# A change to a kernel

A Trainium2 kernel in raw Bass. Each change is traced through the code before it is run; then its result is given, and at the end why.

## The inputs

From the reference program:

~~~python
D_MODEL = 1024
BATCH = 1
SEQ = 1024
DEPTH = 1
MIX_WIDTH = D_MODEL
ATTN_HEAD_DIM = 64
ATTN_WIDTH = MIX_WIDTH // 2
ATTN_HEADS = ATTN_WIDTH // ATTN_HEAD_DIM
ATTN_KV_HEADS = ATTN_HEADS // 4
ATTN_KV_WIDTH = ATTN_KV_HEADS * ATTN_HEAD_DIM
WINDOW = 128
ATTN_BLOCK = 128
HGRN_KEY_DIM = 128
HGRN_WIDTH = MIX_WIDTH - ATTN_WIDTH
HGRN_HEADS = HGRN_WIDTH // HGRN_KEY_DIM
HGRN_VAL_DIM = HGRN_WIDTH // HGRN_HEADS
HGRN_KEY_WIDTH = HGRN_HEADS * HGRN_KEY_DIM
CHUNK = 64
IN_SPLITS = (ATTN_WIDTH, ATTN_KV_WIDTH, ATTN_KV_WIDTH, HGRN_KEY_WIDTH, HGRN_KEY_WIDTH, HGRN_WIDTH, HGRN_WIDTH)
IN_COLS = sum(IN_SPLITS)
IN_OFFSETS = tuple(int(s) for s in np.cumsum(IN_SPLITS)[:-1])
D_FF = ((8 * D_MODEL) // 3 + 255) // 256 * 256
CONV_WIDTH = 3
N_MOD = 6
EPS = 1e-6
POOL_WIDTH = D_MODEL // 2
POOL_WINDOWS = (2, 4, 8, 16)
N_POOL_GROUPS = len(POOL_WINDOWS)
POOL_GROUP_DIM = POOL_WIDTH // N_POOL_GROUPS
DIFF_HEAD_DIM = 64
N_DIFF_HEADS = D_MODEL // (4 * DIFF_HEAD_DIM)
def setup_inputs(seed=0):
    out = dict(first_inputs(seed))
    for name, value in second_inputs(seed + 1).items():
        if name != "x":
            out[name + "_2"] = value
    return out
def setup_inputs(seed=0):
    import zlib
    import numpy as np
    out = dict(_drawn_inputs(seed))
    spreads = {}
    factors = {'mix_norm_g': 3.098,
     'attn_sinks': 64.0,
     'attn_out_g': 9.968,
     'hgrn_lb_logits': 6.619,
     'hgrn_out_g': 5.482,
     'ffn_norm_g': 3.048,
     'conv_b': 8.0,
     'lam_q1_2': 5.934,
     'lam_k1_2': 5.034,
     'lam_q2_2': 64.0,
     'lam_k2_2': 64.0}
    for name, (base, spread) in spreads.items():
        noise = np.random.default_rng([zlib.crc32(name.encode()), seed]).standard_normal(out[name].shape)
        drawn = base * np.exp(spread * noise) if base else spread * noise
        out[name] = jnp.asarray(drawn.astype(out[name].dtype))
    for name, factor in factors.items():
        out[name] = (out[name] * factor).astype(out[name].dtype)
    return out
~~~

## The kernel

This version passes the check below. Parts that the changes do not touch are left out, as marked.

~~~python
import numpy as np
import concourse.bass as bass
from concourse import mybir
from concourse.alu_op_type import AluOpType as ALU
F32 = mybir.dt.float32
F32R = mybir.dt.float32r
U32 = mybir.dt.uint32
ACT = mybir.ActivationFunctionType
AX = mybir.AxisListType
P = 128
D = 1024
T = 1024
KD = D // P
NB = T // P
HALF = 512
FF = 2816
FT = FF // P
FG = FT // 2
EPS = 1e-6
# ... lines 20 to 22 left out
LEVELS = 7
# ... lines 24 to 29 left out
T_F, T_Q, T_I, T_G, T_QA, T_KA, T_VA = 0, 4, 8, 12, 16, 20, 21
# ... lines 31 to 33 left out
M_SHIFT, M_SCALE, M_GATE, M_SHIFT_F, M_SCALE_F, M_GATE_F = (8 * n for n in range(6))
ADA_CHUNK = 512
ADA_FIRST = 4
# ... lines 37 to 42 stand in the diff
for _name, _width in (("c", 8), ("ada_b", 48), ("mix_g", 8), ("b_in", 22), ("attn_g", 4), ("lb0", 4), ("lb1", 4),
                      ("hgrn_g", 4), ("ffn_g", 8), ("cw0", FT), ("cw1", FT), ("cw2", FT), ("cb", FT), ("final_g", 8),
                      ("pool_scale", 4), ("subln", 1), ("pre_g", 8), ("post_g", 8), ("fpre_g", 8), ("fpost_g", 8)):
# ... lines 46 to 48 left out
C_IDENT, C_AMASK, C_LMASK, C_DIST = 0, 128, 384, 384 + LEVELS * 64
# ... lines 50 to 53 left out
U_POOL = U_FFN1 + 6 * FG
# ... lines 55 to 61 left out
UNITS = U_FFN2 + 6 * FG
UPTO = {1: U_OUT, 2: U_OUT, 3: U_OUT, 4: U_FFN1, 5: U_POOL, 6: U_KV, 7: U_BR_B, 8: U_FFN2}
def build(nc, wstream, x_t, ada, cols_d, const_d, sinks_d, lams_d, pool_mix, x_spill, out, upto=99):
# ... lines 65 to 72 left out
    def small(name, n):
        nonlocal o
        t = at(name, [P, n], F32, o)
        o += -(-4 * n // 32) * 32
        return t
# ... lines 78 to 81 left out
    ones = small("ones", 1)
    eps = small("eps", 1)
    warm = small("warm", 1)
    cond = small("cond", 8)
    mod = small("mod", 48)
    gain_m = small("gain_m", 8)
    gain_f = small("gain_f", 8)
    lb = small("lb", 4)
    one_minus_lb = small("one_minus_lb", 4)
# ... lines 91 to 101 stand in the diff
    hg_part = small("hg_part", 8)
    hg_rms = small("hg_rms", 32)
    hg_rinv = small("hg_rinv", 32)
# ... lines 105 to 144 left out
    ada_acc4 = wk("ada_acc4", [P, ADA_FIRST, ADA_CHUNK], F32, 4)
    sq = [wk(f"sq{s}", [P, T], F32, 64 + 4 * s) for s in range(2)]
    sq_sum = wk("sq_sum", [P, T], F32, 0)
    sg = [wk(f"sg{s}", [P, T], F32, 4 + 4 * s) for s in range(2)]
    sg_sum = wk("sg_sum", [P, T], F32, 12)
    y_acc = wk("y_acc", [P, KD, T], F32, 4)
# ... lines 151 to 173 left out
    y2 = xk("y2", [P, KD, T], F32, 48)
    post_t = [wk(f"post_t{s}", [P, T], F32, 8 + 4 * s) for s in range(2)]
    mix_t = [wk(f"mix_t{s}", [P, T], F32, 64 + 4 * s) for s in range(2)]
    ps = [nc.alloc_psum_tensor(f"ps{s}", [P, T], F32) for s in range(4)]
    ident = const[:, C_IDENT:C_IDENT + P]
    def score_bank(n):
        return ps[(3, 0)[n // 2 % 2]][:, (n % 2) * HALF:(n % 2 + 1) * HALF]
    def col(name, n=0, w=1):
        return cols[:, COLS[name][0] + n:COLS[name][0] + n + w]
    def colv(name):
        return cols[:, COLS[name][0]:COLS[name][0] + COLS[name][1]].rearrange("p (n a) -> p n a", a=1)
    def half(t, h):
        return t[:, h * HALF:(h + 1) * HALF]
    def sem(name):
        return nc.alloc_semaphore(name)
    class Chain:
# ... lines 190 to 193 left out
        def step(self, ins):
            ins.then_inc(self.s, 1)
            self.n += 1
        def wait(self, back=0):
            self.eng.wait_ge(self.s, self.value() - back if back else self.value())
# ... lines 199 to 207 left out
    x_ready = [sem(f"x_ready{j}") for j in range(2)]
    ada_first_ready = [sem(f"ada_first_ready{j}") for j in range(ADA_FIRST)]
    cond_ready, ones_ready, eps_ready = sem("cond_ready"), sem("ones_ready"), sem("eps_ready")
# ... lines 211 to 218 stand in the diff
    f_ready, g_ready, hg_act = sem("f_ready"), sem("g_ready"), sem("hg_act")
    hg_k, hg_b, hg_d, hg_qe, hg_e, hg_qem, hg_kem, hg_p = (
        sem(n) for n in ("hg_k", "hg_b", "hg_d", "hg_qe", "hg_e", "hg_qem", "hg_kem", "hg_p"))
    hg_vs, hg_vt, hg_v, hg_kt, hg_ktok, hg_kv, hg_ss, hg_s, hg_cp, hg_dg, hg_dc, hg_o, hg_sq = (
        sem(n) for n in ("hg_vs", "hg_vt", "hg_v", "hg_kt", "hg_ktok", "hg_kv", "hg_ss", "hg_s", "hg_cp", "hg_dg",
                         "hg_dc", "hg_o", "hg_sq"))
# ... lines 225 to 227 left out
        sem(n) for n in ("at_q", "at_s", "at_m", "at_e", "at_t", "at_pt", "at_o", "at_done"))
    at_sq, at_on, at_ot = sem("at_sq"), sem("at_on"), sem("at_ot")
    mixed_hi, mixed_ready = sem("mixed_hi"), sem("mixed_ready")
    x_back = sem("x_back")
# ... lines 232 to 238 stand in the diff
    ba_full, ba_free = sem("ba_full"), sem("ba_free")
    gate_full, gate_tanh, gate_used = sem("gate_full"), sem("gate_tanh"), sem("gate_used")
    q_free, kv_free = sem("q_free"), sem("kv_free")
    vd_t, vd_ready, df_qs, df_s, df_m, df_ex, df_a, df_t, df_atr, df_pv, df_oc = (
        sem(n) for n in ("vd_t", "vd_ready", "df_qs", "df_s", "df_m", "df_ex", "df_a", "df_t", "df_atr",
                         "df_pv", "df_oc"))
# ... lines 245 to 247 left out
    o2_free, x_back2, post_scaled, post_even, post_odd, tile_sums = (
        sem(n) for n in ("o2_free", "x_back2", "post_scaled", "post_even", "post_odd", "tile_sums"))
# ... lines 250 to 279 left out
            for s in range(2):
                load_unit(2 * i + s, s)
# ... lines 282 to 290 stand in the diff
                else:
                    pool.wait_ge(added, count + k)
                    pool.tensor_tensor(total[:, :], total[:, :], src[k % 2][:, :], ALU.add).then_inc(added, 1)
        add_squares(sq, sq_sum, sq_ready, sq_added, 0)
        pool.wait_ge(ones_ready, 1)
        def split(u, s, i, first=False):
# ... lines 297 to 299 left out
            pool.tensor_tensor(w_hi[s][:, :], raw[s][:, :], ones[:, :].broadcast_to([P, 1024]),
# ... lines 301 to 309 left out
        with pool.Fori(0, HEADS) as h:
# ... lines 311 to 313 left out
            pool.tensor_tensor(d_s[0].rearrange("p (c t) -> p c t", c=NB), b3[:, :, P - 1:P].broadcast_to([P, NB, P]),
                               b3, ALU.subtract).then_inc(hg_d, 1)
            for lv in range(LEVELS - 1):
                m = P >> (lv + 1)
                dst = d_s[(lv + 1) % 2].rearrange("p (b a m) -> p b a m", a=2, m=m)
                b4 = b_c.rearrange("p (b a m) -> p b a m", a=2, m=m)
                mid = b4[:, :, 0, m - 1:m].broadcast_to([P, T // (2 * m), m])
                pool.wait_ge(hg_e, 7 * h + (lv + 1))
                pool.tensor_tensor(dst[:, :, 0, :], mid, b4[:, :, 0, :], ALU.subtract)
                pool.tensor_tensor(dst[:, :, 1, :], b4[:, :, 1, :], mid, ALU.subtract).then_inc(hg_d, 1)
# ... lines 324 to 326 left out
        for g in range(HEADS):
            o_g = xw[:, T_QA + g, :].rearrange("p (n f) -> p n f", n=NB)
            pool.tensor_tensor(o_g, o_g, at_rinv[:, :].rearrange("p (n a) -> p n a", a=1).broadcast_to([P, NB, P]),
# ... lines 330 to 342 left out
        def post_odd_tiles(m, tmp):
            for k in range(1, KD, 2):
                pool.wait_ge(post_scaled, KD * m + k + 1)
                pool.tensor_tensor(x[:, k, :], x[:, k, :], tmp[k % 2][:, :], ALU.add).then_inc(post_odd, 1)
# ... lines 347 to 350 left out
    def _(pe):
# ... lines 352 to 368 left out
        def first_pair(u0, hi, lo, ready, count, dst=(ps[0], ps[1])):
            lead = 2
            pe.wait_ge(w_split, 2 * u0 + 2)
            for n in range(KD + lead):
                for s, k in ((0, n), (1, n - lead)):
                    if not 0 <= k < KD:
                        continue
                    if s == 0:
                        pe.wait_ge(ready, count + k + 1)
                    elif k == 0:
                        pe.wait_ge(w_split, 2 * u0 + 4)
                    mm = unit_tile(dst[s], s, 1, k * P, hi, lo, first_k=k, start=(k == 0), stop=(k == KD - 1))
                    if k == KD - 1:
                        mm.then_inc(unit_done, 1)
        def unit_half(dst, s, hf, hi, lo):
            sl = slice(hf * HALF, (hf + 1) * HALF)
            for k in range(KD):
                wsl = slice(k * P, (k + 1) * P)
                pe.matmul(dst, w_hi[s][:, wsl], hi[:, k, sl], start=(k == 0), stop=False)
                pe.matmul(dst, w_hi[s][:, wsl], lo[:, k, sl], start=False, stop=False)
                mm = pe.matmul(dst, w_lo[s][:, wsl], hi[:, k, sl], start=False, stop=(k == KD - 1))
# ... lines 390 to 393 left out
        def branch(u0, hi, lo, full, free):
            with pe.Fori(0, 2) as i:
                for s in range(2):
                    pe.wait_ge(w_split, 2 * (2 * i + (u0 + s)) + 2)
# ... lines 398 to 417 stand in the diff
            return mm
        pe.wait_ge(ones_ready, 1)
        pe.wait_ge(const_ready, 16)
        norm(0)
# ... lines 422 to 428 stand in the diff
            pe.wait_ge(ada_rest_acc, j + 1)
            for n in range(4):
# ... lines 431 to 443 stand in the diff
                pe.wait_ge(w_split, 4 * n + (2 * (U_IN + ATTN_UNITS + f // 2) + 2))
            pe.wait_ge(fill_used, 4 * n + (f + 1))
            mm = unit_half(half(ps[3], 1), f // 2, f % 2, h_hi, h_lo)
            mm.then_inc(unit_done if f % 2 else fill_full, 1)
        def window(n, first=False, with_ada=False):
            kcs = (1,) if first else (0, 1)
            def turn(j):
                pe.wait_ge(at_e, 2 * n + (j + 1))
                pe.wait_ge(at_pt, 2 * n + (j + 1))
                for kc in kcs:
                    for g in range(HEADS):
                        mm = pe.transpose(ps[2][:, (kc * HEADS + g) * P:(kc * HEADS + g + 1) * P],
                                          at_p[j][:, g * 256 + kc * P:g * 256 + (kc + 1) * P], ident)
# ... lines 457 to 503 left out
        with pe.Fori(0, HEADS) as h:
# ... lines 505 to 508 left out
            for n, lv in enumerate(LEVEL_ORDER):
# ... lines 510 to 515 left out
                src = p_s[lv % 3] if lv < LEVELS - 1 else p_next
# ... lines 517 to 519 left out
                bank = score_bank(n)
# ... lines 521 to 561 left out
        gemm(KD, U_OUT, h_hi, h_lo, out_free, first=1)
        norm(1)
        if upto < 5:
            return
        def ffn_phase(f, u0, hready):
# ... lines 567 to 569 left out
            def down(i, unit):
                pe.wait_ge(f["act_ready"], 2 * i)
                for n in range(KD):
# ... lines 573 to 575 left out
                    if n >= 2:
                        pe.wait_ge(f["dn_free"], 8 * i + (n - 9))
# ... lines 578 to 582 left out
            with pe.Fori(1, FG) as i:
# ... lines 584 to 586 left out
                down(i, 6 * i + u0)
                for k in range(2):
                    pe.wait_ge(f["dn_free"], 8 * i + (k - 1))
# ... lines 590 to 602 stand in the diff
        gemm(4, U_POOL, h_hi, h_lo, pl_free, first=1)
        gemm(4, U_Q, h_hi, h_lo, q_free)
        pe.wait_ge(pl_w, 16)
        for g in range(4):
            pe.wait_ge(pl_pooled, g + 1)
            pe.wait_ge(pl_ready, g - 1) if g >= 2 else None
            for h in range(2):
                mm = pe.matmul(half(ps[2 + g % 2], h), pool_w[:, g, :], half(pool_d[:, g, :], h), start=True,
# ... lines 611 to 633 left out
        def gate_half(h, i):
# ... lines 635 to 638 left out
            mm = unit_half(half(ps[3], 1), s, hf, h_hi, h_lo)
            mm.then_inc(unit_done if hf else gate_full, 1)
        with pe.Fori(0, HEADS) as h:
            diff_scores(h, 0)
            gate_half(h, 0)
            for i in range(NB):
                pe.wait_ge(df_a, NB * h + (i + 1))
                for kc in range(i + 1):
                    mm = pe.transpose(ps[2][:, kc * P:(kc + 1) * P], df_e[0][:, kc * P:(kc + 1) * P], ident)
# ... lines 648 to 665 left out
        branch(U_BR_B, do_hi, do_lo, bb_full, bb_free)
        first_pair(U_OUT2, h_hi, h_lo, mx_ready, 0, dst=(ps[2], ps[3]))
        gemm(KD, U_OUT2, h_hi, h_lo, o2_free, first=1)
# ... lines 669 to 677 stand in the diff
        norm(6)
    @block.scalar
    def _(act):
        chain = Chain(act, act_chain)
        def root_table():
            act.wait_ge(eps_ready, 1)
            act.activation(warm[:, :], eps[:, :], ACT.Sqrt)
        def squares(n, src, ready, gain=None):
            root_table()
# ... lines 687 to 702 stand in the diff
                act.activation(h_hi[:, k, :], sq[k % 2][:, :], ACT.Identity,
                               bias=(mod[:, shift + k:shift + k + 1] if shift is not None else 0.0)).then_inc(nrm_hi, 1)
        act.dma_start(const[:, :], const_d).then_inc(const_ready, 16)
# ... lines 706 to 708 left out
        act.activation(cond[:, :], col("c", 0, 8), ACT.Silu).then_inc(cond_ready, 1)
        act.wait_ge(eps_ready, 1)
        norm(0, x, lambda k: act.wait_ge(x_ready[k // 4], 16))
        act.wait_ge(mod_first, 1)
        norm_split(0, M_SHIFT)
# ... lines 714 to 717 left out
        for s, t in enumerate((T_VA, T_KA)):
            act.wait_ge(unit_done, U_IN + s + 1)
            act.activation(xw[:, t, :], ps[s][:, :], ACT.Identity, bias=col("b_in", t)).then_inc(in_free, 1)
        with act.Fori(1, ATTN_UNITS // 2) as i:
            for s in range(2):
                act.wait_ge(unit_done, 2 * i + (U_IN + s + 1))
                act.wait_ge(cols_ready, 16)
                act.activation(xw[:, 2 * i + (T_QA + s - 2), :], ps[s][:, :], ACT.Identity,
                               bias=colv("b_in")[:, 2 * i + (T_QA + s - 2), :]).then_inc(in_free, 1)
# ... lines 727 to 729 left out
        def window(n, first=False):
            lo = P if first else 0
            def exps(j):
                act.wait_ge(at_m, 2 * n + (j + 1))
                for g in range(HEADS):
                    part = at_p[j][:, g * 256 + lo:(g + 1) * 256]
                    act.activation(part, part, ACT.Exp, bias=at_neg[:, 4 * j + g:4 * j + g + 1],
# ... lines 737 to 741 left out
            def filled(f):
# ... lines 743 to 748 left out
                act.activation(xw[:, 2 * n + s, hf * HALF:(hf + 1) * HALF], half(ps[3], 1), ACT.Identity,
                               bias=colv("b_in")[:, 2 * n + s, :]).then_inc(fill_used, 1)
# ... lines 751 to 765 left out
        for h in range(HEADS):
            act.activation(xw[:, T_F + h, :], xw[:, T_F + h, :], ACT.Identity, scale=one_minus_lb[:, h:h + 1],
                           bias=lb[:, h:h + 1]).then_inc(hg_act, 1)
# ... lines 769 to 831 left out
        act.activation(hg_rms[:, :], hg_ssq[:, :], ACT.Sqrt, bias=eps[:, :], scale=1.0 / P).then_inc(hg_root, 1)
        act.activation(at_rms[:, :], at_ssq[:, :], ACT.Sqrt, bias=eps[:, :], scale=1.0 / (4 * P)).then_inc(hg_root, 1)
        for h in range(HEADS):
# ... lines 835 to 837 left out
            act.activation(h_hi[:, 2 * h + 1, :], ps[2 + h % 2][:, :], ACT.Copy, scale=col("attn_g", h)).then_inc(mixed_hi, 1)
        if upto < 4:
            return
        norm(1, x, lambda k: act.wait_ge(out_free, 2 + k + 1))
        norm_split(1, M_SHIFT_F)
        if upto < 5:
            return
        def ffn_phase(f, conv, u0):
            def tile(i, t, tail=False):
                act.wait_ge(unit_done, u0 + 2 * t + 1 if tail else 6 * i + (u0 + 4 * t - 1))
                if conv:
                    act.wait_ge(cols_ready, 16)
                    act.activation(conv_u[:, :], ps[2 * t][:, :], ACT.Identity, scale=colv("cw2")[:, 2 * i + t, :],
                                   bias=colv("cb")[:, 2 * i + t, :]).then_inc(f["conv0"], 1)
# ... lines 852 to 860 left out
                tile(0, t, tail=True)
            with act.Fori(1, FG) as i:
# ... lines 863 to 871 stand in the diff
        act.wait_ge(fin_x, KD)
        act.dma_start(x_spill, x).then_inc(spilled, 16)
# ... lines 874 to 882 left out
        with act.Fori(0, 2) as i:
            for s in range(2):
                act.wait_ge(unit_done, 2 * i + (U_Q + s + 1))
                act.wait_ge(spilled, 16)
                act.activation(qo[:, 2 * i + s, :], ps[s][:, :], ACT.Copy, scale=DH ** -0.5).then_inc(q_free, 1)
        for g in range(4):
            act.wait_ge(pl_mixed, g + 1)
            act.activation(br_hi[:, g, :], ps[2 + g % 2][:, :], ACT.Copy, scale=col("pool_scale", g)).then_inc(pl_hi, 1)
        act.wait_ge(q_free, 2 + 4)
        act.sem_inc(ba_free, 2)
        with act.Fori(0, KD // 2) as i:
            for s in range(2):
# ... lines 895 to 899 left out
                act.activation(gated[:, 2 * i + s, :], ps[s][:, :], ACT.Copy, scale=0.5).then_inc(ba_free, 1)
# ... lines 901 to 905 left out
        for base_t, dst in ((0, df_kv[:, :, 0, :]), (4, vt)):
            with act.Fori(0, 2) as i:
                for s in range(2):
                    act.wait_ge(unit_done, 2 * i + (U_KV + base_t + s + 1))
                    act.wait_ge(pl_pooled, 4)
                    act.activation(dst[:, 2 * i + s, :], ps[s][:, :], ACT.Copy).then_inc(kv_free, 1)
# ... lines 912 to 916 left out
        with act.Fori(0, HEADS) as h:
            act.activation(df_k[:, :], df_kv[:, h, 0, :], ACT.Copy)
            act.activation(df_q[:, 0, :], qo[:, h, 0:P], ACT.Copy).then_inc(df_qs, 1)
            for i in range(NB):
                nk = (i + 1) * P
                act.wait_ge(df_m, NB * h + (i + 1))
                for c in range(2):
                    ins = act.activation(df_e[c][:, 0:nk], df_e[c][:, 0:nk], ACT.Exp, bias=df_neg[:, c:c + 1],
# ... lines 925 to 933 left out
                act.activation(gate_t[i % 2][:, :], half(ps[3], 1), ACT.Tanh, scale=0.5).then_inc(gate_tanh, 1)
# ... lines 935 to 944 left out
        act.activation(df_rms[:, :], df_ssq[:, :], ACT.Sqrt, bias=eps[:, :], scale=1.0 / P).then_inc(df_root, 1)
# ... lines 946 to 948 left out
        for h in range(HEADS):
            act.wait_ge(df_ot, h + 1)
            act.activation(do_hi[:, h, :], ps[h][:, :], ACT.Copy, scale=subln8[:, :]).then_inc(do_hi_ready, 1)
# ... lines 952 to 957 left out
        def out2_tile(k):
            act.wait_ge(unit_done, U_OUT2 + k + 1)
            act.activation(y2[:, k, :], ps[k % 2 if k >= 2 else 2 + k][:, :], ACT.Copy).then_inc(o2_free, 1)
            act.wait_ge(o2_free, 2 + k + 1)
        norm(4, y2, out2_tile)
        root_table()
        for k in range(KD):
            act.wait_ge(post_odd if k % 2 else post_even, k // 2 + 1)
# ... lines 966 to 973 stand in the diff
        ffn_phase(ffn[1], False, U_FFN2)
        norm(6, y_acc, lambda k: act.wait_ge(ffn[1]["dn_free"], 8 * (FG - 1) + k + 1))
# ... lines 976 to 980 left out
    def _(dve):
        chain = Chain(dve, dve_chain)
        def add_square(n, k):
            m = KD * SQ_RUN[n]
            dve.wait_ge(sq_ready, m + k + 1)
# ... lines 986 to 1000 stand in the diff
                    ins = dve.tensor_tensor(h_lo[:, k, :], sq[k % 2][:, :], h_hi[:, k, :].bitcast(F32), ALU.subtract)
                else:
                    ins = dve.scalar_tensor_tensor(h_lo[:, k, :], sq[k % 2][:, :], mod[:, shift + k:shift + k + 1],
                                                   h_hi[:, k, :].bitcast(F32), ALU.add, ALU.subtract)
                ins.then_inc(h_ready, 1)
            for k in range(KD):
# ... lines 1007 to 1014 stand in the diff
            w = ADA_CHUNK // 2
            for k in range(KD):
                for hh in range(2):
                    sl = slice(hh * w, (hh + 1) * w)
                    if k == 0:
                        ins = dve.tensor_scalar(dst[:, sl], src[:, k, sl], cond[:, 0:1], None, ALU.mult)
                    else:
                        chain.wait(1)
                        ins = dve.scalar_tensor_tensor(dst[:, sl], src[:, k, sl], cond[:, k:k + 1], dst[:, sl],
                                                       ALU.mult, ALU.add)
                    if inc is not None and k == KD - 1 and hh == 1:
                        ins.then_inc(inc, 1)
                    else:
                        chain.step(ins)
        dve.wait_ge(cols_ready, 16)
        dve.wait_ge(cond_ready, 1)
        for j in range(ADA_FIRST):
# ... lines 1032 to 1045 stand in the diff
                                            ALU.add, lam_s[:, 0:1]))
        dve.tensor_tensor_reduce(lams[:, 128:192], lams[:, 128:192], lams[:, 192:256], 1.0, 0.0, ALU.mult,
                                 ALU.add, lam_s[:, 1:2]).then_inc(lam_ready, 1)
        dve.wait_ge(lam_exp, 2)
        chain.step(dve.tensor_scalar(one_minus_lb[:, :], lb[:, :], -1.0, 1.0, ALU.mult, ALU.add))
        chain.step(dve.tensor_tensor(neg_lam[:, :], lam_s[:, 3:4], lam_s[:, 2:3], ALU.subtract))
        chain.step(dve.tensor_scalar(subln8[:, :], col("subln"), 1.0 - LAMBDA_INIT, None, ALU.mult))
        chain.wait()
        chain.step(dve.tensor_scalar(neg_lam[:, :], neg_lam[:, :], -LAMBDA_INIT, None, ALU.add))
        mod_v = mod[:, 16:48].rearrange("p (j n) -> p j n", n=4)
        ada_b_v = col("ada_b", 16, 32).rearrange("p (j n) -> p j n", n=4)
# ... lines 1057 to 1060 left out
        def ada_mod(j):
            dve.wait_ge(ada_rest_sum, j + 1)
            dve.tensor_tensor(mod_v[:, j, :], ps[3][:, HALF:HALF + 4], ada_b_v[:, j, :], ALU.add).then_inc(mod_rest, 1)
# ... lines 1064 to 1078 left out
        def window(n, first=False, with_ada=False, last=False):
# ... lines 1080 to 1083 left out
            for j in range(2):
# ... lines 1085 to 1088 left out
                chain.wait()
                chain.step(dve.tensor_reduce(at_max[:, hd], p_v[j][:, :, lo:], AX.X, ALU.max))
                chain.wait()
                chain.step(dve.tensor_tensor(at_max[:, hd], at_max[:, hd], sinks[:, hd], ALU.max))
                chain.wait()
# ... lines 1094 to 1102 left out
            for j in range(2):
# ... lines 1104 to 1106 left out
                chain.wait()
                chain.step(dve.reciprocal(at_rec[:, hd], at_sum[:, hd]))
                chain.wait()
# ... lines 1110 to 1137 left out
        chain.wait(1)
        chain.step(dve.memset(resets.rearrange("p (c t) -> p c t", c=NB)[:, :, 0:1], 0.0))
        chain.wait()
        dve.wait_ge(f_ready, HEADS)
        lmask = const[:, C_LMASK:C_LMASK + LEVELS * 64].bitcast(U32).rearrange("p (l t) -> p l t", l=LEVELS)
        def copy_scores(h, n):
# ... lines 1144 to 1152 left out
            dst = s_t.rearrange("p (c b a m) -> p c b a m", c=NB, a=2, m=m)[:, :, :, 1, :]
            msk = lmask[:, lv, :].rearrange("p (a b m) -> p a b m", a=1, m=m).broadcast_to([P, NB, P // (2 * m), m])
            dat = score_bank(n).rearrange("p (c b m) -> p c b m", c=NB, m=m)
            dve.copy_predicated(dst, msk, dat).then_inc(hg_cp, 1)
# ... lines 1157 to 1163 left out
        def state_step(h, c):
# ... lines 1165 to 1168 left out
            chain.wait()
            ins = dve.scalar_tensor_tensor(state[:, (c + 1) * P:(c + 2) * P], state[:, c * P:(c + 1) * P],
# ... lines 1171 to 1177 left out
        def decays(h, ahead=0):
            dve.tensor_tensor_scan(b_c, resets, xw[:, (T_LN + ahead) + h, :], 0.0, ALU.mult, ALU.add).then_inc(hg_b, 1)
        def hgrn_head(h, last=False):
            dve.tensor_scalar(k_f, xw[:, T_F + h, :], -1.0, 1.0, ALU.mult, ALU.add).then_inc(hg_k, 1)
# ... lines 1182 to 1224 left out
        dve.reciprocal(hg_rinv[:, :], hg_rms[:, :]).then_inc(hg_inv, 1)
        dve.reciprocal(at_rinv[:, :], at_rms[:, :]).then_inc(hg_inv, 1)
        dve.wait_ge(hg_inv, 1)
        dve.wait_ge(hg_sq, HEADS + 1)
        def hg_gate(h):
            dve.wait_ge(hg_ot, h + 1)
            dve.wait_ge(hg_act, 3 + HEADS)
            dve.scalar_tensor_tensor(xw[:, T_G + h, :], ps[h % 2][:, :], col("hgrn_g", h), xw[:, T_G + h, :], ALU.mult,
                                     ALU.mult).then_inc(hg_done, 1)
        def mixed_low(h):
# ... lines 1235 to 1238 left out
            dve.scalar_tensor_tensor(h_lo[:, 2 * h + 1, :], ps[2 + h % 2][:, :], col("attn_g", h),
                                     h_hi[:, 2 * h + 1, :].bitcast(F32), ALU.mult, ALU.subtract).then_inc(mixed_ready, 1)
        for h in range(HEADS):
            dve.tensor_tensor(hb[:, 12 + h, :].rearrange("p (c t) -> p c t", c=NB),
                              xw[:, T_I + h, :].rearrange("p (c t) -> p c t", c=NB),
                              hg_rinv[:, 8 * h:8 * h + 8].rearrange("p (c a) -> p c a", a=1).broadcast_to([P, NB, P]),
# ... lines 1245 to 1256 left out
        gate_m = mod[:, M_GATE:M_GATE + 8]
        gate_f = mod[:, M_GATE_F:M_GATE_F + 8]
        dve.sem_inc(out_free, 2)
        for n in range(KD):
            dve.wait_ge(unit_done, U_OUT + n + 1)
            dve.scalar_tensor_tensor(x[:, n, :], ps[n % 2][:, :], gate_m[:, n:n + 1], x[:, n, :],
                                     ALU.mult, ALU.add).then_inc(out_free, 1)
# ... lines 1264 to 1270 stand in the diff
            def product(i, t, first=False):
                u, v = ps[2 * t], ps[2 * t + 1]
                if conv:
                    dve.wait_ge(f["conv0"], 2 * i + (t + 1))
                    chain.step(dve.scalar_tensor_tensor(conv_u[:, 1:], u[:, 0:T - 1], colv("cw1")[:, 2 * i + t, :],
                                                        conv_u[:, 1:], ALU.mult, ALU.add))
                    chain.wait()
                    dve.scalar_tensor_tensor(conv_u[:, 2:], u[:, 0:T - 2], colv("cw0")[:, 2 * i + t, :],
                                             conv_u[:, 2:], ALU.mult, ALU.add).then_inc(f["conv"], 1)
# ... lines 1280 to 1288 left out
            def down(i, unit, last=False):
                for n in range(KD):
# ... lines 1291 to 1294 left out
                    residual(n, ps[2 + n % 2]).then_inc(f["dn_free"], 1)
                    if last and n:
                        add_square(last_norm, n - 1)
# ... lines 1298 to 1301 left out
            with dve.Fori(1, FG) as i:
# ... lines 1303 to 1308 left out
                chain.leave(FG - 1)
            down(FG, u0 + 6 * FG - 2, last=True)
# ... lines 1311 to 1331 stand in the diff
        if upto < 6:
            return
        dve.wait_ge(pl_free, 2 + 4)
        for g, w in enumerate(WINDOWS):
            p = pool_p[:, g, :]
            src = p
            if g:
                dve.wait_ge(pl_pooled, g)
            for r in range(g + 1):
                sh = 1 << r
                dst = pool_s[r % 2]
                chain.wait()
                dve.tensor_copy(dst[:, 0:sh], src[:, 0:sh])
                chain.step(dve.tensor_tensor(dst[:, sh:], src[:, sh:], src[:, 0:T - sh], ALU.add))
                src = dst
            chain.wait()
            edge = pool_s[(g + 1) % 2][:, 0:16]
            chain.step(dve.tensor_tensor(edge, src[:, 0:16], const[:, C_CNT + 16 * g:C_CNT + 16 * g + 16], ALU.mult))
            chain.wait()
            dve.tensor_tensor(pool_d[:, g, 0:16], edge, p[:, 0:16], ALU.subtract)
            dve.scalar_tensor_tensor(pool_d[:, g, 16:], src[:, 16:], 1.0 / w, p[:, 16:], ALU.mult,
                                     ALU.subtract).then_inc(pl_pooled, 1)
        for g in range(4):
            dve.wait_ge(pl_hi, g + 1)
            dve.scalar_tensor_tensor(br_lo[:, g, :], ps[2 + g % 2][:, :], col("pool_scale", g),
# ... lines 1357 to 1360 left out
        bias = const[:, C_DIST:C_DIST + T]
# ... lines 1362 to 1366 left out
        def diff_head(h, gate):
            for i in range(NB):
# ... lines 1369 to 1371 left out
                chain.wait()
# ... lines 1373 to 1377 left out
                chain.wait()
# ... lines 1379 to 1385 left out
                chain.wait()
                chain.step(dve.scalar_tensor_tensor(df_ratio[:, :], df_rec[:, 1:2], df_sum[:, 0:1], neg_lam[:, :],
                                                    ALU.mult, ALU.mult))
                chain.wait()
                dve.scalar_tensor_tensor(df_e[0][:, 0:nk], df_e[1][:, 0:nk], df_ratio[:, :], df_e[0][:, 0:nk],
                                         ALU.mult, ALU.add).then_inc(df_a, 1)
# ... lines 1392 to 1396 left out
        def gate_a(n, hf, t):
            sl = slice(hf * HALF, (hf + 1) * HALF)
            return dve.scalar_tensor_tensor(gated[:, n, sl], t[:, :], 1.0, gated[:, n, sl], ALU.add, ALU.mult)
        def gate_b_tile(n, hf, t):
            return dve.tensor_scalar(gate_b[:, n - KD, hf * HALF:(hf + 1) * HALF], t[:, :], 1.0, None, ALU.add)
# ... lines 1402 to 1406 left out
        for h in range(2):
            for i in range(NB):
                sl = slice(i * P, (i + 1) * P)
                ins = dve.tensor_tensor_reduce(vt[:, h, sl], qo[:, h, sl], qo[:, h, sl], 1.0, 0.0, ALU.mult, ALU.add,
# ... lines 1411 to 1413 left out
        chain.step(dve.reciprocal(df_rinv[:, :], df_rms[:, :]))
        chain.wait()
        for h in range(HEADS):
            o_h = qo[:, h, :].rearrange("p (n f) -> p n f", n=NB)
            dve.tensor_tensor(o_h, o_h, df_rinv[:, NB * h:NB * h + NB].rearrange("p (n a) -> p n a", a=1)
                              .broadcast_to([P, NB, P]), ALU.mult).then_inc(df_on, 1)
# ... lines 1420 to 1430 left out
        for n in range(KD):
# ... lines 1432 to 1435 left out
            chain.step(dve.scalar_tensor_tensor(mix_t[n % 2][:, :], ps[n % 2][:, :], 0.5, gate_b[:, n, :], ALU.mult,
                                                ALU.mult))
            chain.wait()
            dve.tensor_tensor(gated[:, n, :], gated[:, n, :], mix_t[n % 2][:, :], ALU.add).then_inc(bb_free, 1)
# ... lines 1440 to 1464 stand in the diff
        dve.wait_ge(y_zero, 1)
# ... lines 1466 to 1472 stand in the diff
    r = np.arange(P)
    t[:, C_IDENT:C_IDENT + P] = np.eye(P)
    rel = P + r[:, None] - np.arange(2 * P)[None, :]
# ... lines 1476 to 1491 left out
def branch_units(w):
    u = up_units(w)
    return u.reshape(KD // 2, 2, P, HALF).transpose(0, 2, 1, 3).reshape(KD // 2, P, D)
def ffn_units(first, second, down):
    a, b = up_units(first), up_units(second)
    d = down.reshape(FG, 2, P, 2, 4, P).transpose(0, 3, 2, 4, 1, 5).reshape(FT, P, D)
    order = [a[0], b[0], a[1], b[1]]
    for i in range(1, FG):
        order += [a[2 * i], b[2 * i], d[2 * i - 2], d[2 * i - 1], a[2 * i + 1], b[2 * i + 1]]
    return np.stack(order + [d[FT - 2], d[FT - 1]])
def kernel(**inputs):
# ... lines 1503 to 1505 left out
    heads = np.arange(D // 2).reshape(2, HEADS, DH).transpose(1, 0, 2).reshape(-1)
# ... lines 1507 to 1548 left out
~~~

## The check

Each version is built for the chip and then run in the instruction-level simulator with its race detector on. The run must end, and the outputs must be finite and agree with the reference within bounds. A version can fail by a data race, a semaphore race, a deadlock, NaN or inf, wrong values, a read of memory that it has not written, or a refusal by the build. The simulator fills memory that was never written with NaN and refuses most reads of bytes that still belong to an earlier tile.

## Change 1, to the kernel above

~~~diff
--- before.py
+++ after.py
@@ -37,6 +37,7 @@
 ADA_REST = 8
 SQ_RUN = {0: 0, 1: 1, 2: 2, 4: 3, 5: 4, 6: 5}
 ADD_RUN = {0: 0, 1: 1, 2: 2, 4: 3, 6: 4}
+NORM_BANK = {0: 3, 1: 3, 2: 2, 3: 3, 4: 2, 5: 3, 6: 0}
 ADA_BLOCKS = ADA_REST - 3
 COLS = {}
 _n = 0
@@ -91,11 +92,7 @@
     subln8 = small("subln8", 1)
     neg_lam = small("neg_lam", 1)
     lam_s = small("lam_s", 4)
-    rms = small("rms", 8)
-    rinv = small("rinv", 8)
-    ms3 = small("ms3", 8)
-    rms3 = small("rms3", 8)
-    rinv3 = small("rinv3", 8)
+    eps_sq = small("eps_sq", 1)
     gain_3 = small("gain_3", 8)
     chunk_decay = small("chunk_decay", 8)
     hg_ssq = small("hg_ssq", 32)
@@ -211,8 +208,8 @@
     ada_first_acc, ada_first_sum, mod_first = sem("ada_first_acc"), sem("ada_first_sum"), sem("mod_first")
     ada_rest_ready, ada_rest_acc, ada_rest_sum, mod_rest = (sem("ada_rest_ready"), sem("ada_rest_acc"),
                                                             sem("ada_rest_sum"), sem("mod_rest"))
-    sq_ready, sq_added, stat_ready, rms_ready, rinv_ready, rb_ready = (
-        sem("sq_ready"), sem("sq_added"), sem("stat_ready"), sem("rms_ready"), sem("rinv_ready"), sem("rb_ready"))
+    sq_ready, sq_added, stat_ready, rms_ready, rinv_ready = (
+        sem("sq_ready"), sem("sq_added"), sem("stat_ready"), sem("rms_ready"), sem("rinv_ready"))
     nrm_scaled, nrm_hi, h_ready = sem("nrm_scaled"), sem("nrm_hi"), sem("h_ready")
     in_free = sem("in_free")
     fill_full, fill_used = sem("fill_full"), sem("fill_used")
@@ -232,7 +229,7 @@
     out_free = sem("out_free")
     ffn = [{n: sem(f"ffn{b}_{n}") for n in ("conv0", "conv", "silu", "act", "hi", "act_ready", "dn_full",
                                             "dn_free")} for b in (1, 2)]
-    fin_x, fin_ms, sg_ready, sg_added = sem("fin_x"), sem("fin_ms"), sem("sg_ready"), sem("sg_added")
+    fin_x, sg_ready, sg_added = sem("fin_x"), sem("sg_ready"), sem("sg_added")
     spilled = sem("spilled")
     pl_free, pl_w, pl_pooled, pl_mixed, pl_hi, pl_ready = (
         sem(n) for n in ("pl_free", "pl_w", "pl_pooled", "pl_mixed", "pl_hi", "pl_ready"))
@@ -282,9 +279,10 @@
     @block.gpsimd
     def _(pool):
         pool.memset(ones[:, :], 1.0).then_inc(ones_ready, 1)
+        pool.memset(eps_sq[:, :], EPS * EPS)
         pool.memset(eps[:, :], EPS).then_inc(eps_ready, 1)
         def add_squares(src, total, ready, added, count):
-            for k in range(KD):
+            for k in range(KD - 1):
                 pool.wait_ge(ready, count + k + 1)
                 if k == 0:
                     pool.tensor_copy(total[:, :], src[0][:, :]).then_inc(added, 1)
@@ -398,20 +396,17 @@
                     for n in range(2):
                         pe.wait_ge(free, 4 * i + (2 * s + n + 1))
                         unit_tile(ps[n], s, 4, n * 4 * P, hi, lo).then_inc(unit_done if n else full, 1)
-        def token_sums(dst, src):
-            for j in range(NB):
-                mm = pe.matmul(dst[:, j:j + 1], src[:, j * P:(j + 1) * P], ones[:, :], start=True, stop=True)
-            return mm
-        def spread(dst, src):
-            for j in range(NB):
-                mm = pe.matmul(dst[:, j * P:(j + 1) * P], src[:, j:j + 1].broadcast_to([P, P]), ident,
-                               start=True, stop=True)
+        def spread_sums(dst, src, start, stop, factor=ones):
+            for j in range(2):
+                mm = pe.matmul(half(dst, j), factor[:, :].broadcast_to([P, P]), half(src, j), start=start, stop=stop)
+                if stop:
+                    mm.then_inc(stat_ready, 1)
             return mm
         def norm(n):
-            pe.wait_ge(sq_added, KD * (ADD_RUN[n] + 1))
-            token_sums(ps[3], sq_sum).then_inc(stat_ready, 1)
-            pe.wait_ge(rinv_ready, n + 1)
-            spread(ps[2], rinv).then_inc(rb_ready, 1)
+            pe.wait_ge(sq_added, (KD - 1) * (ADD_RUN[n] + 1))
+            spread_sums(ps[NORM_BANK[n]], sq_sum, True, False)
+            pe.wait_ge(sq_ready, KD * (SQ_RUN[n] + 1))
+            spread_sums(ps[NORM_BANK[n]], sq[1], False, True)
         def transposes(dst, src, n=NB):
             for j in range(n):
                 mm = pe.transpose(dst[:, j * P:(j + 1) * P], src[:, j * P:(j + 1) * P], ident)
@@ -422,7 +417,7 @@
         for j in range(16):
             if j % 4 == 0:
                 pe.wait_ge(ada_first_acc, j // 4 + 1)
-            mm = pe.matmul(ps[3][:, 16 + j:17 + j], ada_acc4[:, j // 4, (j % 4) * P:(j % 4 + 1) * P], ones[:, :],
+            mm = pe.matmul(ps[2][:, j:j + 1], ada_acc4[:, j // 4, (j % 4) * P:(j % 4 + 1) * P], ones[:, :],
                            start=True, stop=True)
         mm.then_inc(ada_first_sum, 1)
         def ada_chunk(j):
@@ -431,13 +426,13 @@
                 mm = pe.matmul(ps[3][:, HALF + n:HALF + n + 1], ada_rest[:, 0, n * P:(n + 1) * P], ones[:, :],
                                start=True, stop=True)
             mm.then_inc(ada_rest_sum, 1)
-        pe.wait_ge(mod_first, 1)
         first_pair(U_IN, h_hi, h_lo, h_ready, 0)
         ada_chunk(0)
         with pe.Fori(1, ATTN_UNITS // 2) as i:
             gemm_pair(i, U_IN, h_hi, h_lo, in_free)
             ada_chunk(i)
         pe.wait_ge(in_free, 2 + 1)
+        pe.wait_ge(mod_first, 1)
         transposes(ps[2], xw[:, T_VA, :]).then_inc(va_t, 1)
         def fill(n, f):
             if f % 2 == 0:
@@ -590,13 +585,16 @@
                     up(1, k, 6 * i + (u0 + 2 + k))
             down(FG, u0 + 6 * FG - 2)
         ffn_phase(ffn[0], U_FFN1, KD)
-        pe.wait_ge(sq_added, KD * (ADD_RUN[2] + 1))
-        token_sums(ps[3], sq_sum)
-        pe.wait_ge(sg_added, KD)
-        token_sums(ps[3][:, NB:], sg_sum).then_inc(stat_ready, 2)
-        pe.wait_ge(rinv_ready, 4)
-        spread(ps[2], rinv3).then_inc(rb_ready, 1)
-        spread(ps[3], rinv).then_inc(rb_ready, 1)
+        pe.wait_ge(sq_added, (KD - 1) * (ADD_RUN[2] + 1))
+        spread_sums(ps[0], sq_sum, True, False)
+        spread_sums(ps[1], sq_sum, True, False, eps)
+        pe.wait_ge(sg_added, KD - 1)
+        spread_sums(ps[1], sg_sum, False, False)
+        pe.wait_ge(sq_ready, KD * (SQ_RUN[2] + 1))
+        spread_sums(ps[1], sq[1], False, False, eps)
+        pe.wait_ge(sg_ready, KD)
+        spread_sums(ps[1], sg[1], False, True)
+        spread_sums(ps[0], sq[1], False, True)
         if upto < 6:
             return
         first_pair(U_POOL, h_hi, h_lo, h_ready, 2 * KD)
@@ -669,9 +667,9 @@
         norm(4)
         for k in range(KD):
             pe.wait_ge(sq_ready, KD * SQ_RUN[5] + k + 1)
-            token_sums(ps[3][:, NB * (k + 1):], sq[k % 2]).then_inc(tile_sums, 1)
-        pe.wait_ge(rinv_ready, 6)
-        spread(ps[2], rinv).then_inc(rb_ready, 1)
+            mm = spread_sums(ps[NORM_BANK[5]], sq[k % 2], k == 0, k == KD - 1)
+            if k < KD - 1:
+                mm.then_inc(tile_sums, 1)
         if upto < 9:
             return
         ffn_phase(ffn[1], U_FFN2, 3 * KD)
@@ -687,16 +685,20 @@
             for k in range(KD):
                 ready(k)
                 if k >= 2:
-                    act.wait_ge(sq_added, KD * ADD_RUN[n] + k - 1)
+                    act.wait_ge(sq_added, (KD - 1) * ADD_RUN[n] + k - 1)
                 act.activation(sq[k % 2][:, :], src[:, k, :], ACT.Square).then_inc(sq_ready, 1)
                 if gain is not None:
                     if k >= 2:
                         act.wait_ge(sg_added, k - 1)
                     act.activation(sg[k % 2][:, :], src[:, k, :], ACT.Square, scale=gain(k)).then_inc(sg_ready, 1)
-        def norm(n, src, ready, gain=None):
-            squares(n, src, ready, gain)
-            act.wait_ge(stat_ready, n + 1)
-            act.activation(rms[:, :], ps[3][:, 0:NB], ACT.Sqrt, bias=eps[:, :], scale=1.0 / D).then_inc(rms_ready, 1)
+        def roots(n, dst, src, bias):
+            for j in range(2):
+                act.wait_ge(stat_ready, 2 * n + j + 1)
+                act.activation(half(dst, j), half(src, j), ACT.Sqrt, bias=bias[:, :], scale=1.0 / D).then_inc(rms_ready, 1)
+        def norm(n, src, ready):
+            squares(n, src, ready)
+            bank = ps[NORM_BANK[n]]
+            roots(n, bank, bank, eps)
         def norm_split(m, shift=None):
             for k in range(KD):
                 act.wait_ge(nrm_scaled, KD * m + k + 1)
@@ -863,9 +865,9 @@
                 for t in range(2):
                     tile(i, t)
         ffn_phase(ffn[0], True, U_FFN1)
-        norm(2, x, lambda k: act.wait_ge(ffn[0]["dn_free"], 8 * (FG - 1) + k + 1), gain=lambda k: col("final_g", k))
-        act.wait_ge(fin_ms, 1)
-        act.activation(rms3[:, :], ms3[:, :], ACT.Sqrt, bias=eps[:, :], scale=1.0 / D).then_inc(rms_ready, 1)
+        squares(2, x, lambda k: act.wait_ge(ffn[0]["dn_free"], 8 * (FG - 1) + k + 1), gain=lambda k: col("final_g", k))
+        roots(2, ps[2], ps[1], eps_sq)
+        roots(3, ps[3], ps[0], eps)
         norm_split(2)
         if upto < 6:
             return
@@ -966,8 +968,7 @@
             if k >= 2:
                 act.wait_ge(tile_sums, k - 1)
             act.activation(sq[k % 2][:, :], x[:, k, :], ACT.Square).then_inc(sq_ready, 1)
-        act.wait_ge(stat_ready, 6)
-        act.activation(rms[:, :], ms3[:, :], ACT.Sqrt, bias=eps[:, :], scale=1.0 / D).then_inc(rms_ready, 1)
+        roots(5, ps[NORM_BANK[5]], ps[NORM_BANK[5]], eps)
         norm_split(3)
         if upto < 9:
             return
@@ -986,15 +987,15 @@
             if k == 0:
                 dve.tensor_copy(sq_sum[:, :], sq[0][:, :]).then_inc(sq_added, 1)
             else:
-                dve.wait_ge(sq_added, KD * ADD_RUN[n] + k)
+                dve.wait_ge(sq_added, (KD - 1) * ADD_RUN[n] + k)
                 dve.tensor_tensor(sq_sum[:, :], sq_sum[:, :], sq[k % 2][:, :], ALU.add).then_inc(sq_added, 1)
-        def norm(n, added=KD - 1):
-            for k in range(added, KD):
-                add_square(n, k)
-            dve.wait_ge(rms_ready, n + 1)
-            dve.reciprocal(rinv[:, :], rms[:, :]).then_inc(rinv_ready, 1)
-            dve.wait_ge(rb_ready, n + 1)
-        def norm_split(m, src, gain, shift=None):
+        def norm(n):
+            bank = ps[NORM_BANK[n]]
+            for j in range(2):
+                dve.wait_ge(rms_ready, 2 * n + j + 1)
+                dve.reciprocal(half(bank, j), half(bank, j)).then_inc(rinv_ready, 1)
+            dve.wait_ge(rinv_ready, 2 * n + 2)
+        def norm_split(m, n, src, gain, shift=None):
             def low(k):
                 dve.wait_ge(nrm_hi, KD * m + k + 1)
                 if shift is None:
@@ -1007,8 +1008,8 @@
                 if k >= 2:
                     low(k - 2)
                     dve.wait_ge(h_ready, KD * m + k - 1)
-                dve.scalar_tensor_tensor(sq[k % 2][:, :], src[:, k, :], gain(k), ps[2][:, :], ALU.mult,
-                                         ALU.mult).then_inc(nrm_scaled, 1)
+                dve.scalar_tensor_tensor(sq[k % 2][:, :], src[:, k, :], gain(k), ps[NORM_BANK[n]][:, :],
+                                         ALU.mult, ALU.mult).then_inc(nrm_scaled, 1)
             low(KD - 2)
             low(KD - 1)
         def ada_sum(dst, src, inc=None):
@@ -1032,14 +1033,14 @@
             dve.wait_ge(ada_first_ready[j], 16)
             ada_sum(ada_acc4[:, j, :], ada_first[:, j, :, :], ada_first_acc)
             if j == ADA_FIRST - 2:
-                norm(0, added=KD)
+                norm(0)
         dve.wait_ge(ada_first_sum, 1)
-        chain.step(dve.tensor_tensor(mod[:, 0:16], ps[3][:, 16:32], col("ada_b", 0, 16), ALU.add))
+        chain.step(dve.tensor_tensor(mod[:, 0:16], ps[2][:, 0:16], col("ada_b", 0, 16), ALU.add))
         chain.wait()
         dve.scalar_tensor_tensor(gain_m[:, :], mod[:, M_SCALE:M_SCALE + 8], 1.0, col("mix_g", 0, 8), ALU.add,
                                  ALU.mult).then_inc(mod_first, 1)
         dve.wait_ge(mod_first, 1)
-        norm_split(0, x, lambda k: gain_m[:, k:k + 1], M_SHIFT)
+        norm_split(0, 0, x, lambda k: gain_m[:, k:k + 1], M_SHIFT)
         dve.wait_ge(lam_loaded, 16)
         chain.step(dve.tensor_tensor(one_minus_lb[:, :], col("lb0", 0, 4), col("lb1", 0, 4), ALU.subtract))
         chain.step(dve.tensor_tensor_reduce(lams[:, 0:64], lams[:, 0:64], lams[:, 64:128], 1.0, 0.0, ALU.mult,
@@ -1264,7 +1265,7 @@
             if n:
                 add_square(1, n - 1)
         norm(1)
-        norm_split(1, x, lambda k: gain_f[:, k:k + 1], M_SHIFT_F)
+        norm_split(1, 1, x, lambda k: gain_f[:, k:k + 1], M_SHIFT_F)
         if upto < 5:
             return
         def ffn_phase(f, conv, u0, last_norm, residual):
@@ -1311,21 +1312,12 @@
         ffn_phase(ffn[0], True, U_FFN1, 2,
                   lambda n, acc: dve.scalar_tensor_tensor(x[:, n, :], acc[:, :], gate_f[:, n:n + 1], x[:, n, :],
                                                           ALU.mult, ALU.add))
-        add_square(2, KD - 1)
         chain.step(dve.tensor_tensor(gain_3[:, :], col("final_g", 0, 8), col("pre_g", 0, 8), ALU.mult))
-        dve.wait_ge(rms_ready, 3)
-        dve.reciprocal(rinv[:, :], rms[:, :]).then_inc(rinv_ready, 1)
-        dve.wait_ge(rinv_ready, 3)
-        chain.step(dve.tensor_tensor(ms3[:, :], rinv[:, :], rinv[:, :], ALU.mult))
+        norm(2)
         chain.wait()
-        dve.tensor_tensor(ms3[:, :], ms3[:, :], ps[3][:, NB:2 * NB], ALU.mult).then_inc(fin_ms, 1)
-        dve.wait_ge(rms_ready, 4)
-        chain.step(dve.reciprocal(rinv3[:, :], rms3[:, :]))
-        chain.wait()
-        dve.tensor_tensor(rinv3[:, :], rinv3[:, :], rinv[:, :], ALU.mult).then_inc(rinv_ready, 1)
-        dve.wait_ge(rb_ready, 3)
-        norm_split(2, x, lambda k: gain_3[:, k:k + 1])
-        dve.wait_ge(rb_ready, 4)
+        dve.wait_ge(stat_ready, 8)
+        norm_split(2, 2, x, lambda k: gain_3[:, k:k + 1])
+        norm(3)
         for k in range(KD):
             dve.scalar_tensor_tensor(x[:, k, :], x[:, k, :], col("final_g", k), ps[3][:, :], ALU.mult,
                                      ALU.mult).then_inc(fin_x, 1)
@@ -1440,25 +1432,24 @@
             if n:
                 mixed_low(n - 1)
         mixed_low(KD - 1)
-        def post(m, y, gain, tmp):
+        def post(m, n, y, gain, tmp):
             def add(k):
                 dve.wait_ge(post_scaled, KD * m + k + 1)
                 dve.tensor_tensor(x[:, k, :], x[:, k, :], tmp[k % 2][:, :], ALU.add).then_inc(post_even, 1)
             for k in range(KD):
                 if k >= 2:
                     dve.wait_ge(post_odd if k % 2 else post_even, KD // 2 * m + k // 2)
-                dve.scalar_tensor_tensor(tmp[k % 2][:, :], y[:, k, :], col(gain, k), ps[2][:, :], ALU.mult,
-                                         ALU.mult).then_inc(post_scaled, 1)
+                dve.scalar_tensor_tensor(tmp[k % 2][:, :], y[:, k, :], col(gain, k), ps[NORM_BANK[n]][:, :],
+                                         ALU.mult, ALU.mult).then_inc(post_scaled, 1)
                 if k % 2:
                     add(k - 1)
-        norm(4, added=0)
+        for k in range(KD - 1):
+            add_square(4, k)
+        norm(4)
         dve.wait_ge(x_back2, 16)
-        post(0, y2, "post_g", post_t)
-        dve.wait_ge(tile_sums, KD)
-        dve.tensor_reduce(ms3[:, :], ps[3][:, NB:NB * (KD + 1)].rearrange("p (k j) -> p j k", k=KD), AX.X,
-                          ALU.add).then_inc(stat_ready, 1)
-        norm(5, added=KD)
-        norm_split(3, x, lambda k: col("fpre_g", k))
+        post(0, 4, y2, "post_g", post_t)
+        norm(5)
+        norm_split(3, 5, x, lambda k: col("fpre_g", k))
         if upto < 9:
             return
         dve.memset(y_acc[:, :, :], 0.0).then_inc(y_zero, 1)
@@ -1466,7 +1457,7 @@
         ffn_phase(ffn[1], False, U_FFN2, 6,
                   lambda n, acc: dve.tensor_tensor(y_acc[:, n, :], y_acc[:, n, :], acc[:, :], ALU.add))
         norm(6)
-        post(1, y_acc, "fpost_g", sq)
+        post(1, 6, y_acc, "fpost_g", sq)
     block_cm.__exit__(None, None, None)
 def constants():
     t = np.zeros((P, NCONST), np.float32)
~~~

### Trace

1. The hunks in order.
 - A table NORM_BANK is added: {0:3, 1:3, 2:2, 3:3, 4:2, 5:3, 6:0}.
 - The small tiles rms, rinv, ms3, rms3 and rinv3 go; eps_sq comes. The semaphores rb_ready and fin_ms go.
 - Pool: a memset of eps_sq; add_squares makes 7 trips.
 - PE: spread_sums replaces token_sums and spread. The first ada sums move to ps[2][:, 0:16], and the mod_first wait moves down. The tail of norm 2 is new, and norm 5 accumulates in ps[3].
 - ACT: roots, thresholds of 7 per run, eps_sq bias.
 - DVE: norm inverts in PSUM, seven add_square calls per run, norm_split and post take a bank, and the ms3 arithmetic goes.

2. sq_added. Run 0 is Pool, k=0..6, which gives 7. Run 1: "if n: add_square(1, n - 1)" gives 7. Run 2: "if last and n" gives 7, and the separate add_square(2, KD - 1) is gone. Norm 4 has its own loop of 7. Norm 6 gets 7 from ffn_phase. The PE thresholds are 7, 14, 21, 28 and 35, which match ADD_RUN 0..4. Inside run 2, add_square k=3 waits for 14+3. ACT at k=7 waits 7*ADD_RUN+6, so tile 5 has left sq[1] before tile 7 enters it. At k=2 it waits for +1, so tile 0 is out of sq[0]. These counts agree.

3. Is tile 7 counted exactly once? sq_sum holds tiles 0..6. PE then waits "sq_ready, KD * (SQ_RUN[n] + 1)" and adds sq[1], and 7 % 2 is 1. Yes. The same holds for sg: sg_added reaches 7, sg_ready reaches 8, and sg[1] is tile 7.

4. stat_ready. Each stopping spread_sums increments twice, once per half. Norm 0 gives 1,2 and norm 1 gives 3,4. The ps[1] group gives 5,6 and the ps[0] group 7,8. Norm 4 gives 9,10, norm 5 gives 11,12, norm 6 gives 13,14. ACT waits 2n+j+1 with n=0,1,2,3,4,5,6, the same numbers. roots(2) reads ps[1] after 5 and 6; roots(3) reads ps[0] after 7 and 8. rms_ready and rinv_ready rise by 2 per n in the same order. The printed incrementers of each are one engine alone, and the DVE increment of stat_ready is removed.

5. Accumulation. ps[s] is [128, 1024] fp32, so each half is one 2 KiB bank of 512 columns. The Trainium skill's PSUM page says a starting matmul clears the written bits of its whole bank. Could the interleaved groups in ps[0] and ps[1] destroy each other? Their four halves are four banks, so no start touches another group. In norm 5 only k=0 starts and k=7 stops, in both halves.

6. Arithmetic of norm 2. The old factor was rinv/sqrt(rinv²·G/D + eps), with rinv² = 1/(S/D+eps). That equals 1/sqrt((G + eps·S)/D + eps²). ps[1] holds eps·sum(0..6) + G(0..6) + eps·tile 7 + G(7), and the bias is EPS*EPS. They agree. 1e-12 is an ordinary fp32 value. ps[0] yields rinv for x.

7. eps_sq has no increment of its own. Is its first read ordered? It precedes the eps memset on Pool, and both split partitions alike among the cores, so each core writes eps_sq for its partitions first. eps_ready comes from the later memset, and ACT waits for it in root_table. PE reads eps only after sq_added, which follows ACT's squares and hence eps_ready.

8. In-place PSUM work. ACT reads and writes half 0 while PE may write half 1, another bank. DVE inverts half 0 while ACT roots half 1, again separate. All writes are 4-byte, and DVE has one PSUM tensor input. The matmul reads a step-0 stationary operand [P, P] and 512 moving fp32 columns, with one bank of output.

9. Norm 0. ps[3] now carries the factors. Does ada_chunk(0), which writes ps[3][:, HALF+n], hit DVE's reads? It stands after first_pair, whose k=7 trip waits for h_ready 8. DVE's low(7) gives that after scale 7, so all eight ps[3] reads are over. The first ada sums go to ps[2] and are read by DVE before mod_first; the next PE write of ps[2] is transposes, behind the mod_first wait. first_pair uses ps[0] and ps[1] only. Dropping the earlier wait exposes nothing.

10. Norm 1 uses ps[3]. Its earlier readers are the mixed tiles; mixed_ready feeds U_OUT's inputs. ffn_phase's ps[2]/ps[3] tiles follow the full h_ready of first_pair.

11. Norm 2. sq_added 21 puts DVE past residual 7, since add_square(2, 6) follows it; ps[0] and ps[1] were consumed by the products earlier. ACT writes ps[2] and ps[3] after dn_free 8*FG, reached by its k=7 square. Can DVE overwrite sq[1] while PE still reads it for ps[0]? norm(2) assures only stat 6, but "dve.wait_ge(stat_ready, 8)" stands before norm_split(2). gain_3 is covered by chain.wait(). PE's first_pair into ps[0] waits h_ready 17, which needs nrm_hi, which ACT issues after roots(3) has read ps[0]. The pooled matmuls into ps[2]/ps[3] wait for pl_pooled, behind DVE's fin_x loop.

12. Norm 4 uses ps[2], whose tile 0 ACT copied before squaring it. Norm 5 writes ps[3] while DVE's post reads ps[2]: different banks. tile_sums reaches 7; ACT's k=7 waits for 6, so tile 5's matmuls have read sq[1]. PE k=7 increments stat_ready only, once per matmul. DVE's sq writes follow rms 12, hence stat 12.

13. Norm 6 uses ps[0], free after the last product. post(1) writes sq after norm(6), so stat 14 protects sq[1].

14. Is there a cycle at norm 2 or 5? In norm 2, PE needs squares and sums only; ACT needs stat; DVE needs rms and stat 8. In norm 5, post drives x tiles, ACT squares, PE sums, then roots. None waits backwards.

15. Left-out lines could use a removed name or wait for sg_added 8; that is not printed. Space shrinks, as five 32-byte slots become one.

16. The riskiest access is DVE's rewrite of sq[1] at norm_split(2) beside PE's final ps[0] matmuls; the stat_ready 8 wait closes it. No fault is found in the printed lines, so the forecast is that the check is met.

Verdict before the run: it passes the check (chance of passing: 86 in 100).

### Result

The version passed the check.

## Why change 1 passed

A near version failed with a data race:

~~~text
RaceCondition: Single-core race (core 0)
WRITE(sq1_108) without proper synchronization with prior op READ(sq1_108) which is PE instruction #5463, but this WRITE is only synchronized with PE instructions through #5462.
Prior Instruction I-2540 :  PE Matmult out=[dt.float32@ps0_set:[[1024, 128], [1, 512]]] in=[dt.float32@sq1_108_set:[[1024, 128], [1, 512]], dt.float32@ones_59_set:[[1, 128], [0, 128]]] start_tensor_calc=False stop_tensor_calc=True tile_size=(128, 128) tile_position=(0, 0)  update:S[stat_ready]++1
[cut]
~~~

From that version to this one:

~~~diff
--- before.py
+++ after.py
@@ -1316,4 +1316,5 @@
         norm(2)
         chain.wait()
+        dve.wait_ge(stat_ready, 8)
         norm_split(2, 2, x, lambda k: gain_3[:, k:k + 1])
         norm(3)
~~~

The weakest spot is the end of norm 2. PE issues `spread_sums(ps[1], sg[1], False, True)`, whose two matmuls bring stat_ready to 5 and 6, and only then `spread_sums(ps[0], sq[1], False, True)`, which brings it to 7 and 8 and still reads sq[1]. DVE's `norm(2)` waits for rinv_ready 6. That rests on rms_ready 6, hence on stat_ready 6. At k = 1 `norm_split(2, 2, ...)` writes sq[1] with no wait of its own.

The added `dve.wait_ge(stat_ready, 8)` is the only difference from the near version. Its message names PE instruction #5463: a Matmult into ps0 reading sq1_108, with `stat_ready` ++1, while the WRITE is ordered only through #5462. That fits the first of the two last ps[0] matmuls. #5462 is then likely the stat_ready 6 matmul, though the message does not print that instruction. With value 8 reached, both reads are complete.

The rule, from the message: a write must be ordered after the earlier read by the other engine. The wait values come from the code. The kernel before the change had `dve.wait_ge(rb_ready, 3)` there, behind PE's token sums. Elsewhere `norm(n)` itself reaches the last stat_ready of its group, because only norm 2 shares squares with a second group. No page conflicts.

The trace in hindsight. The forecast was right. Step 11 decided it: it asked whether DVE could overwrite sq[1] during the ps[0] matmuls, saw that norm(2) assures stat_ready 6, and closed this with the wait for 8. Step 16 named the same access as the riskiest. Recounted: sq_added 7, 14, 21, 28, 35; stat_ready 2 per norm up to 14; tile_sums 7; h_ready 17 for first_pair.

Step 10 rests partly on left-out lines (the mixed tiles and parts of ffn_phase), and step 15 leaves a removed name or an sg_added 8 wait open. The pass settles both for the simulator, and the build accepted the operands of step 8. Timing on a chip is not run.

To carry over. When one source buffer feeds two accumulation groups that signal one semaphore, check that the buffer's next writer waits for the count of the last group that reads it, beyond the count that makes its own data ready.
